# A change to a kernel

A Trainium2 kernel in raw Bass. Each change is traced through the code before it is run; then its result is given, and at the end why.

## The inputs

From the reference program:

~~~python
D_MODEL = 1024
BATCH = 1
SEQ = 512
DEPTH = 2
N_BRANCHES = 4
BRANCH_WIDTH = D_MODEL // 4
HEAD_DIM = 64
N_HEADS = BRANCH_WIDTH // HEAD_DIM
HGRN_CHUNK = 64
IDX_HEADS = 8
IDX_DIM = 32
TOPK_MAX = 256
Q_BLOCK = 128
ROPE_THETA = 10000.0
RWKV_W_LORA = 32
RWKV_A_LORA = 32
RWKV_V_LORA = 32
RWKV_G_LORA = 64
RWKV_COLS = 3 * BRANCH_WIDTH + RWKV_W_LORA + RWKV_A_LORA + RWKV_G_LORA
D_FF = 4 * D_MODEL
NORM_EPS = 1e-6
RWKV_GN_EPS = 64e-5
MASK_VALUE = -1e30
COL_SIZES = (
    BRANCH_WIDTH, BRANCH_WIDTH, BRANCH_WIDTH, BRANCH_WIDTH,
    BRANCH_WIDTH, BRANCH_WIDTH, BRANCH_WIDTH,
    IDX_HEADS * IDX_DIM, IDX_DIM, IDX_HEADS,
    RWKV_COLS,
    BRANCH_WIDTH, BRANCH_WIDTH, BRANCH_WIDTH, N_HEADS,
    N_BRANCHES * D_MODEL,
)
IN_COLS = sum(COL_SIZES)
kernel_name = 'hybrid_gated_hgrn2_dsa_rwkv7_fox'
F32 = jnp.float32
_drawn_inputs = setup_inputs
def setup_inputs(seed: int = 0) -> dict:
    key = jax.random.key(seed)
    ks = jax.random.split(key, 32)
    W = BRANCH_WIDTH
    def nrm(k, shape, scale):
        return scale * jax.random.normal(k, shape, F32)
    def gain(k, n):
        return 1.0 + nrm(k, (DEPTH, n), 0.02)
    return {
        'x': nrm(ks[0], (BATCH, SEQ, D_MODEL), 1.0),
        'norm_mix_pre': gain(ks[1], D_MODEL),
        'norm_mix_post': gain(ks[2], D_MODEL),
        'norm_mlp_pre': gain(ks[3], D_MODEL),
        'norm_mlp_post': gain(ks[4], D_MODEL),
        'w_in': nrm(ks[5], (DEPTH, D_MODEL, IN_COLS), D_MODEL ** -0.5),
        'w_branch': nrm(ks[6], (DEPTH, N_BRANCHES, W, D_MODEL), W ** -0.5),
        'w_out': nrm(ks[7], (DEPTH, D_MODEL, D_MODEL), D_MODEL ** -0.5),
        'hgrn_lb_logits': nrm(ks[8], (DEPTH, W), 1.0),
        'hgrn_norm_w': gain(ks[9], HEAD_DIM),
        'fox_f_bias': 2.0 + nrm(ks[10], (DEPTH, N_HEADS), 0.5),
        'rwkv_mu': jax.random.uniform(ks[11], (DEPTH, RWKV_COLS), F32),
        'rwkv_w0': -3.0 + nrm(ks[12], (DEPTH, W), 1.0),
        'rwkv_w2': nrm(ks[13], (DEPTH, RWKV_W_LORA, W), 0.5 * RWKV_W_LORA ** -0.5),
        'rwkv_a0': nrm(ks[14], (DEPTH, W), 0.5),
        'rwkv_a2': nrm(ks[15], (DEPTH, RWKV_A_LORA, W), RWKV_A_LORA ** -0.5),
        'rwkv_g2': nrm(ks[16], (DEPTH, RWKV_G_LORA, W), RWKV_G_LORA ** -0.5),
        'rwkv_k_k': 0.85 + nrm(ks[17], (DEPTH, W), 0.05),
        'rwkv_k_a': 1.0 + nrm(ks[18], (DEPTH, W), 0.05),
        'rwkv_r_k': nrm(ks[19], (DEPTH, N_HEADS, HEAD_DIM), 0.1),
        'rwkv_ln_w': gain(ks[20], W),
        'rwkv_ln_b': nrm(ks[21], (DEPTH, W), 0.02),
        'rwkv_v0': nrm(ks[22], (DEPTH - 1, W), 0.5),
        'rwkv_v1': nrm(ks[23], (DEPTH - 1, W, RWKV_V_LORA), W ** -0.5),
        'rwkv_v2': nrm(ks[24], (DEPTH - 1, RWKV_V_LORA, W), RWKV_V_LORA ** -0.5),
        'w_up': nrm(ks[25], (DEPTH, D_MODEL, D_FF), D_MODEL ** -0.5),
        'w_down': nrm(ks[26], (DEPTH, D_FF, D_MODEL), D_FF ** -0.5),
    }
def setup_inputs(seed=0):
    import zlib
    import numpy as np
    out = dict(_drawn_inputs(seed))
    spreads = {}
    factors = {'norm_mlp_pre': 2.72,
     'norm_mlp_post': 2.907,
     'hgrn_norm_w': 13.517,
     'rwkv_ln_w': 19.107,
     'rwkv_ln_b': 18.539,
     'norm_mix_post': 2.749,
     'fox_f_bias': 5.521,
     'rwkv_r_k': 4.058}
    for name, (base, spread) in spreads.items():
        noise = np.random.default_rng([zlib.crc32(name.encode()), seed]).standard_normal(out[name].shape)
        drawn = base * np.exp(spread * noise) if base else spread * noise
        out[name] = jnp.asarray(drawn.astype(out[name].dtype))
    for name, factor in factors.items():
        out[name] = (out[name] * factor).astype(out[name].dtype)
    return out
~~~

## The kernel

This version passes the check below. Parts that the changes do not touch are left out, as marked.

~~~python
import numpy as np
import concourse.bass as bass
from concourse import mybir
from contextlib import ExitStack
LAYERS, T, D = 2, 512, 1024
P = 128
KT = D // P
W = D // 4
HD = 64
H = W // HD
NT = T // P
FT = W // P
IH, IDIM, TOPK = 8, 32, min(256, T // 4)
# ... lines 14 to 19 left out
HT = T // 2
HALF = [slice(n * HT, (n + 1) * HT) for n in range(2)]
# ... lines 22 to 26 left out
SM_IK, SM_F, SM_IW = 0, 32, 64
# ... lines 28 to 78 left out
    at = 0
    def place(key, steps, limit):
        nonlocal at
        at = max(at, min(at + steps, END[INDEX[limit]]))
# ... lines 83 to 86 left out
        at = max(at, end)
# ... lines 88 to 150 left out
CC, _n = {}, 0
for name, n in (("ones", P), ("eps", 1), ("ident", P), ("blk", P), ("roth", P), ("roti", P), ("rep", P), ("reprot", P),
                ("cneg", P), ("slt", P), ("sle", P), ("sgt", P), ("sel", H), ("seg", T)):
    CC[name] = _n
# ... lines 155 to 158 left out
def constants():
# ... lines 160 to 176 left out
    sel = np.zeros((P, H))
# ... lines 178 to 194 left out
class Signal:
    def __init__(self, handle, name, per_layer):
        self.handle, self.name, self.per_layer, self.count = handle, name, per_layer, 0
    def at(self, layer, k):
        return self.handle, layer * self.per_layer + k
    def up(self, times=1):
        self.count += times
        return self.handle, 1
def trunk_kernel(nc, x_in, wproj, wmerge, wrest, par_in, con_in, mask_in, rope_in, out):
# ... lines 204 to 206 left out
    MUL, ADD, SUB = ALU.mult, ALU.add, ALU.subtract
    ctx = ExitStack()
    with ctx:
        def sb(name, shape, dt=f32):
            return ctx.enter_context(nc.sbuf_tensor(name, shape, dt))
        signals = []
        def signal(name, per_layer):
            signals.append(Signal(ctx.enter_context(nc.semaphore(name)), name, per_layer))
            return signals[-1]
        x = sb("x", [P, KT, T])
        hn = [sb(f"hn_{n}", [P, KT, T], f32r) for n in ("hi", "lo")]
        y = [sb(f"y_{n}", [P, 2, FT, T], f32r) for n in ("hi", "lo")]
        whi = sb("w_hi", [P, SLOTS, CH], f32r)
        wlo0 = nc.sbuf_base
        wraw = sb("w_raw", [P, SLOTS, CH])
        assert nc.sbuf_base == wlo0 + SLOTS * CH * 4
        wlo = nc.alloc_sbuf_tensor_at("w_lo", [P, SLOTS, CH], f32r, offset=wlo0)
# ... lines 224 to 228 left out
        slab0 = nc.sbuf_base
        slab = sb("slab", [P, 20, FT * T])
        assert nc.sbuf_base == slab0 + 20 * FT * T * 4
        wx = [nc.alloc_sbuf_tensor_at(f"wx_{n}", [P, 2, CH], dt, offset=slab0 + i * FT * T * 4)
# ... lines 233 to 242 stand in the diff
        rstd = sb("rstd", [P, T])
        small = sb("small", [P, T])
        iw = sb("iw", [P, NT, IH])
        st = sb("st", [P, FT, HD])
        lb = sb("lb", [P, 2, FT])
        col = sb("col", [P, 8, 8])
        rstd_t = sb("rstd_t", [P, NT])
        npre = sb("next_pre", [P, KT])
        v1st = sb("v1st", [P, FT, T])
        ps = [ctx.enter_context(nc.psum_tensor(f"bank{i}", [P, 512], f32)) for i in range(8)]
        def S(i, half=None):
            v = slab[:, i, :].rearrange("p (t n) -> p t n", t=FT)
            return v if half is None else v[:, half, :]
        def C(name, lo=0, hi=P, n=P):
            return con[lo:hi, CC[name]:CC[name] + n]
        def pcol(name, i=0, lo=0, hi=P):
            return par[lo:hi, PC[name] + i:PC[name] + i + 1]
        def gain_col(name, m):
            return npre[:, m:m + 1] if name == "npre" else pcol(name, m)
        def heads(ap):
            return ap.rearrange("p (h t) -> p h t", h=H)
        def over_heads(ap):
            return ap[:, None, :].to_broadcast([P, H, P])
# ... lines 266 to 269 left out
        def level_half(side, k, n, half):
            m = (side * len(LEVELS) + k) * P
            v = halves(msk[:, m:m + P], n, half)
            return v[:, None, :, :].to_broadcast([P, H, P // (2 * n), n])
        def level(side, k):
            m = (side * len(LEVELS) + k) * P
# ... lines 276 to 282 left out
        v2w = par[0:32, NPAR + 320:NPAR + 576]
        once = ctx.enter_context(nc.semaphore("tables_loaded"))
        ones_loaded = ctx.enter_context(nc.semaphore("ones_loaded"))
        par_first = ctx.enter_context(nc.semaphore("params_first_loaded"))
# ... lines 287 to 292 stand in the diff
        rope_in_ = signal("rope_loaded", 16)
        w_arrived = [ctx.enter_context(nc.semaphore(f"weights_arrived_{s}")) for s in range(SLOTS + 2)]
        par_loaded = signal("params_loaded", 32)
        x_tiles = signal("x_updated", 4 * KT)
        dense_done = signal("dense_done", UNITS)
        w_hi_done = signal("weights_hi_ready", CHUNKS)
        w_split = signal("weights_split", CHUNKS)
        act_took = signal("act_took_dense", ACT0)
# ... lines 301 to 307 stand in the diff
        o_sq = signal("out_squared", KT + 4)
        d_sq = signal("down_squared", KT + 4)
        out_half = signal("out_first_half_done", 4)
        down_half = signal("down_first_half_done", 4)
        down_half_took = signal("down_first_half_added", 4)
        sumsq = signal("sum_of_squares", 6)
# ... lines 314 to 319 stand in the diff
        h_hi = signal("h_hi_ready", 4 * KT)
        h_ready = signal("h_ready", 4 * KT)
        h_raw = signal("h_normalized_raw", KT)
        h_norm_hi = signal("h_normalized_hi", KT)
# ... lines 324 to 356 left out
        at_lg = signal("logits_ready", 32)
# ... lines 358 to 366 left out
        d_c = signal("d_cumulated", 1)
        d_bc = signal("d_cumulated_broadcast", H)
# ... lines 369 to 420 left out
        def _(sp):
# ... lines 422 to 427 left out
            def load_x(i):
                n, k0, k1 = X_PARTS[i]
                sp.dma_start(x[:, k0:k1, HALF[n]], x_rows[:, k0:k1, HALF[n]]).then_inc(x_loaded[i], 16)
# ... lines 431 to 441 left out
            sp.dma_start(con[:, NHEAD:NCON], con_in[:, NHEAD:NCON]).then_inc(once, 16)
# ... lines 443 to 473 left out
            for i in range(4):
                n, k0, k1 = i // 2, i % 2 * 4, i % 2 * 4 + 4
                sp.wait_ge(x_tiles.handle, LAYERS * 4 * KT + n * KT + k1)
                sp.dma_start(out_rows[:, k0:k1, HALF[n]], x[:, k0:k1, HALF[n]]).then_inc(stored, 16)
            sp.wait_ge(stored, 64)
        @block.tensor
        def _(pe):
            pe.wait_ge(ones_loaded, 16)
            pe.wait_ge(cleared, 1)
            mm = pe.matmul
            with pe.Fori(0, LAYERS) as L:
# ... lines 485 to 534 left out
                def enter():
                    for n in range(2):
                        for pair in range(2):
                            if n == 0:
                                pe.wait_ge(*w_split.at(L, 2 * pair + 2))
                            for k in range(KT):
                                if pair == 0:
                                    pe.wait_ge(*h_ready.at(L, n * KT + k + 1))
                                for d in (2 * pair, 2 * pair + 1):
                                    ins = product3(bank(d)[:, HALF[n]], weights(d, k), [v[:, k, HALF[n]] for v in u], k == 0, k == KT - 1)
                                    if n == 1 and k == KT - 1:
                                        ins.then_inc(*dense_done.up())
                                if (n, pair, k) == (1, 1, 3):
                                    pe.wait_ge(*entry_added.at(L, 1))
                                    mm(ps[5][:, :], C("ones"), xsq[:, 0, :]).then_inc(*sumsq.up())
                    step[0] = END[3]
                def half_sum(b, n, first, last, *terms):
                    for k, term in enumerate(terms):
                        ins = mm(ps[b][:, HALF[n]], C("ones"), term[:, HALF[n]], start=first and k == 0, stop=last and k == len(terms) - 1)
                    if last:
                        ins.then_inc(*sumsq.up())
                def attention(which, q, k, v, pt):
                    base = 16 * which
                    def logits(p):
# ... lines 559 to 563 left out
                        for side in range(2):
                            lo = side * HD
                            ins = mm(ps[4 + side][:, 0:n], q[lo:lo + HD, t, b * P:(b + 1) * P], k[lo:lo + HD, t, 0:n],
                                     start=True, stop=last)
                            if last:
# ... lines 569 to 575 stand in the diff
                            pe.wait_ge(*at_pt.at(L, base + i))
                        for j in range(i // H + 1):
                            ins = pe.transpose(ps[6][:, j * P:(j + 1) * P], S(6 + i % 4 // 2, i % 2)[:, j * P:(j + 1) * P],
                                               C("ident"))
                        ins.then_inc(*at_tr.up())
                    def outputs(p):
# ... lines 582 to 586 left out
                        for j in range(b + 1):
                            for side in range(2):
                                i, h = 2 * p + side, 2 * t + side
                                ins = mm(ps[7][side * HD:(side + 1) * HD, o0:o0 + P], v[:, j, h * HD:(h + 1) * HD],
# ... lines 591 to 612 left out
                def lora_out(i_, b):
                    lo = i_ // FT * 32
# ... lines 615 to 627 left out
                for lv in range(8):
                    dense(("a_level", lv))
                    pe.wait_ge(*a_ops.at(L, lv + 1))
                    for pair in (0, 2):
                        if lv:
                            pe.wait_ge(*a_sc_used.at(L, (lv - 1) * NT + pair + 2))
                        for i in range(4):
                            c, t = pair + i // 2, i % 2
                            cs = slice(c * P, (c + 1) * P)
                            for b in (pair, pair + 1):
                                lo = (b % 2) * HD
# ... lines 639 to 659 left out
                v_ = slab[:, 4, :].rearrange("p (c n) -> p c n", c=NT)
                kh_ = slab[:, 7, :].rearrange("p (c n) -> p c n", c=NT)
                pe.wait_ge(*act_took.at(L, TAKEN_BY["act"][INDEX[("ai", 1)]]))
                for c in range(NT):
# ... lines 664 to 667 left out
                    for t in range(FT):
                        for h in (2 * t, 2 * t + 1):
                            lo = (h % 2) * HD
# ... lines 671 to 676 left out
                    for h in range(H):
                        lo, t = (h % 2) * HD, h // 2
# ... lines 679 to 684 left out
                for t in range(FT):
                    mm(ps[4 + t][:, :], C("blk"), S(19, t), start=True, stop=True).then_inc(*a_ss.up())
# ... lines 687 to 693 left out
                for r, (src, t, con_name) in enumerate(((8, 0, "roth"), (8, 1, "roth"), (9, 0, "roth"), (9, 1, "roth"),
# ... lines 695 to 697 left out
                    mm(ps[4 + r % 2][:, :], C(con_name), S(src, t), start=True, stop=True).then_inc(*b_rot.up())
                    dense(("b_rope", r))
                mm(ps[6][:, :], C("rep", 0, IDIM), small[0:IDIM, :], start=True, stop=True).then_inc(*b_rep.up())
                pe.wait_ge(*b_rope.at(L, 5))
                mm(ps[4][:, :], C("reprot", 0, IDIM), small[0:IDIM, :], start=True, stop=True).then_inc(*b_rot.up())
# ... lines 703 to 706 left out
                for b in range(1, NT):
                    for t in range(2):
                        if n_ix:
                            pe.wait_ge(*b_relu.at(L, n_ix))
                        for j in range(4):
                            lo = j * IDIM
                            mm(ps[4 + j][:, 0:(b + 1) * P], S(11)[lo:lo + IDIM, t, b * P:(b + 1) * P],
                               S(0, 1)[lo:lo + IDIM, 0:(b + 1) * P], start=True, stop=True).then_inc(*b_ix.up())
# ... lines 715 to 737 left out
                for t in range(FT):
                    pe.wait_ge(*c_sq.at(L, t + 1))
                    mm(ps[4 + t][:, :], C("blk"), S(5, t), start=True, stop=True).then_inc(*c_ss.up())
                dense(("c_prep", 0))
                for t in range(FT):
                    pe.wait_ge(*c_vgs.at(L, 2))
                    pe.wait_ge(*c_bsq.at(L, 1 + t))
                    mm(ps[6 + t][:, :], C("blk"), S(0, t), start=True, stop=True).then_inc(*c_ss.up())
# ... lines 746 to 762 left out
                for c in range(NT):
                    cs = slice(c * P, (c + 1) * P)
                    for i, ops in ((0, ((BB, AA), (KK, AA))), (2, ((BB, RT), (KK, RT))), (4, ((AA, BB),))):
# ... lines 766 to 771 left out
                        for m, (a_, b_) in enumerate(ops):
                            for t in range(FT):
                                for side in range(2):
                                    lo = side * HD
# ... lines 776 to 809 left out
                    for t in range(FT):
                        for side in range(2):
                            lo = side * HD
# ... lines 813 to 830 left out
                    def pair(t):
                        for side in range(2):
                            h = 2 * t + side
                            yield slice(side * HD, side * HD + HD), slice(h * HD, (h + 1) * HD), slice(h * P, (h + 1) * P)
                    for t in range(FT):
                        ts_ = slice(t * P, (t + 1) * P)
                        for ls, hs, hp in pair(t):
                            mm(ps[6][ls, ts_], st[ls, t, :], RT[ls, t, cs], start=True, stop=False)
                        for ls, hs, hp in pair(t):
                            mm(ps[6][ls, ts_], U_[:, hs], RBm[:, hp], start=False, stop=False)
                        for ls, hs, hp in pair(t):
                            ins = mm(ps[6][ls, ts_], tm[2][:, c, hs], RKm[:, hp], start=False, stop=True)
                    ins.then_inc(*c_y.up())
                    for t in range(FT):
                        ts_ = slice(t * HD, (t + 1) * HD)
                        for ls, hs, hp in pair(t):
                            mm(ps[7][ls, ts_], tm[1][:, c, hs], U_[:, hs], start=True, stop=False)
                        for ls, hs, hp in pair(t):
                            ins = mm(ps[7][ls, ts_], tm[0][:, c, hs], tm[2][:, c, hs], start=False, stop=True)
# ... lines 850 to 853 left out
                for t in range(FT):
                    mm(ps[4 + t][:, :], C("blk"), S(3, t), start=True, stop=True).then_inc(*c_mean.up())
                dense(("c_norm", 0))
                for t in range(FT):
# ... lines 858 to 860 left out
                    mm(ps[6 + t][:, :], C("blk"), S(5, t), start=True, stop=True).then_inc(*c_var.up())
                dense(("c_norm", 1))
                for t in range(FT):
                    pe.wait_ge(*c_cen.at(L, 1))
                    mm(ps[4 + t][:, :], lora[64:128, t * P:(t + 1) * P], S(15, 0)[64:128, :], start=True, stop=True)\
                        .then_inc(*c_g.up())
# ... lines 867 to 876 stand in the diff
                attention(1, S(10), S(11), slab[:, 12, :].rearrange("p (c n) -> p c n", c=NT), 8)
                dense("branches")
                outs = INDEX[("out", 0)]
                o0 = CHUNK_OF[outs]
# ... lines 881 to 896 left out
                        ins = out_rows_of(m, k)
                    ins.then_inc(*dense_done.up())
                for n in range(2):
                    for m in range(4, KT):
                        if n == 0:
                            pe.wait_ge(*w_split.at(L, o0 + m + 1))
# ... lines 903 to 923 stand in the diff
                def ready(q, b, j):
                    pe.wait_ge(*w_split.at(L, q * 16 + (MLP_CHUNK0 + 16 * b + j + 1)))
                    pe.wait_ge(*dve_took.at(L, q * 16 + (DVE0 + 16 * b + j - 3)))
                def units(q, b, times, j0, j1):
                    for j in range(j0, j1):
                        ready(q, b, j)
                        for k in range(KT):
                            if j == 8:
                                pe.wait_ge(*u_ready.at(L, q * 8 + (8 * b + k + 1)))
                            ins = unit(q, b, j, k, hn if j < 8 else u)
                        ins.then_inc(*dense_done.up(times))
                for n in range(2):
                    for pair in range(2):
                        if n == 0:
                            pe.wait_ge(*w_split.at(L, MLP_CHUNK0 + 2 * pair + 2))
                        for k in range(KT):
                            if pair == 0:
                                pe.wait_ge(*h_ready.at(L, (2 + n) * KT + k + 1))
                            for j in (2 * pair, 2 * pair + 1):
                                ins = unit(0, 0, j, k, hn, HALF[n])
                                if n == 1 and k == KT - 1:
                                    ins.then_inc(*dense_done.up())
                            if (n, pair, k) == (0, 0, 2):
                                pe.wait_ge(*o_sq.at(L, 12))
                                half_sum(0, 1, False, True, tmp[:, 2, :], tmp[:, 3, :])
# ... lines 949 to 954 left out
                mm(ps[1][:, :], C("ones"), xsq[:, 0, :]).then_inc(*sumsq.up())
                units(0, last, 1, 11, 12)
                for n in range(2):
                    for j in range(12, 16):
                        if n == 0:
                            ready(0, last, j)
# ... lines 961 to 980 stand in the diff
        def _(act):
            fn = act.activation
            def link(ins, sig=act_step):
                ins.then_inc(*sig.up())
                act.wait_ge(*sig.at(L, sig.count))
            act.dma_start(par[:, 0:NPAR], par_in[0:1, :, 0:NPAR].rearrange("a p n -> (a p) n")).then_inc(par_first, 16)
            act.dma_start(con[:, 0:NHEAD], con_in[:, 0:NHEAD]).then_inc(ones_loaded, 16)
            act.preload_act_table(ACT.Ln)
            act.wait_ge(par_first, 16)
            def split_x(m, n, hi, gain):
                fn(hi[:, m, HALF[n]], x[:, m, HALF[n]], ACT.Copy, scale=gain_col(gain, m)).then_inc(*h_hi.up())
                return fn(xsq[:, m, HALF[n]], x[:, m, HALF[n]], ACT.Square)
            for n in range(2):
                for m in range(KT):
                    act.wait_ge(x_tiles.handle, n * KT + m + 1)
                    fn(u[0][:, m, HALF[n]], x[:, m, HALF[n]], ACT.Copy, scale=pcol("pre", m)).then_inc(h_hi.handle, 1)
# ... lines 997 to 999 left out
                    fn(xsq[:, m, HALF[n]], x[:, m, HALF[n]], ACT.Square).then_inc(in_sq.handle, 1)
            with act.Fori(0, LAYERS) as L:
# ... lines 1002 to 1068 left out
                def norm_hi(m):
                    act.wait_ge(*h_raw.at(L, m + 1))
                    fn(hn[0][:, m, :], tmp[:, m % 4, :], ACT.Copy).then_inc(*h_norm_hi.up())
                def norm_rstd(total, done, b, cols=slice(0, T), **bias):
                    act.wait_ge(*sumsq.at(L, total))
                    link(fn(rstd[:, cols], ps[b][:, cols], ACT.Ln, scale=1.0 / D, **bias))
                    fn(rstd[:, cols], rstd[:, cols], ACT.Exp, scale=-0.5).then_inc(*rstd_done.up())
# ... lines 1076 to 1238 left out
                X_, XT_, R_ = c_halves[4:7]
                for c in range(NT):
                    take(("c_mask", c, 1))
                    for k_ in range(11):
                        act.wait_ge(*c_xx.at(L, 11 * c + k_ + 1))
                        n = LEVELS[k_ // 2 + 1]
                        tgt, bk, side = (X_, 5, 0) if k_ % 2 == 0 and k_ < 10 else (XT_, 6, 1)
# ... lines 1246 to 1282 left out
                fn(s5, s5, ACT.Ln, bias=C("ones", SM_F, SM_F + H, 1)).then_inc(*d_ln.up())
                take(("d_prep", 0))
                for h in range(H):
                    act.wait_ge(*d_bc.at(L, h + 1))
# ... lines 1287 to 1292 left out
                def out_taken(m, n=None):
                    cols = slice(0, T) if n is None else HALF[n]
                    act.wait_ge(*(out_half.at(L, m - 3) if n == 0 else dense_done.at(L, outs + m + 1)))
                    if n == 0 and m > 4:
                        act.wait_ge(*added.at(L, m - 4))
# ... lines 1298 to 1300 left out
                    fn(tmp[:, m % 4, cols] if m else rstd[:, :], b_, ACT.Square).then_inc(*o_sq.up())
                    if n != 0:
                        fn(mix[:, m, cols], b_, ACT.Copy).then_inc(*act_took.up())
# ... lines 1304 to 1333 left out
                def square(m, n=None):
                    cols = slice(0, T) if n is None else HALF[n]
                    act.wait_ge(*(down_half_took.at(L, m - 3) if n == 0 else dve_took.at(L, DVE0 + 16 * (QUARTERS - 1) + 8 + m + 1)))
                    if n == 0 and m > 4:
                        act.wait_ge(*added.at(L, 3 + m - 4))
                    fn(tmp[:, m % 4, cols] if m else rstd[:, :], acc[:, m, cols], ACT.Square).then_inc(*d_sq.up())
# ... lines 1340 to 1344 left out
                def relu(q, b, j, times):
# ... lines 1346 to 1348 left out
                    fn(tmp[:, j % 4, :], ps[4 + j % 4][:, :], ACT.Relu).then_inc(*relu_done.up(times))
# ... lines 1350 to 1394 left out
        def _(pool):
# ... lines 1396 to 1403 left out
            with pool.Fori(0, LAYERS) as L:
# ... lines 1405 to 1412 left out
                def add_square(squares, j, m):
                    pool.wait_ge(*squares.at(L, m + 1))
                    if m > 1:
                        pool.wait_ge(*added.at(L, 3 * j + m - 1))
                    pool.tensor_tensor(rstd[:, :], rstd[:, :], tmp[:, m % 4, :], ADD).then_inc(*added.up())
                first_out = CHUNK_OF[INDEX[("out", 0)]]
                for c in range(AHEAD + 1, MLP_CHUNK0 + AHEAD + 1):
# ... lines 1420 to 1422 left out
                    for d in range(MLP0):
                        name, m, kind, _ = DENSE[d]
                        if kind == "br" and name != "branch0" and CHUNK_OF[d] == c - AHEAD - ((name, m // 4) == ("branch1", 0)):
                            pool.wait_ge(*product.at(L, TAKEN_BY["dve"][d]))
                            pool.tensor_tensor(acc[:, m, :], acc[:, m, :], tmp[:, m % 4, :], ADD).then_inc(*merged.up())
# ... lines 1428 to 1438 left out
                for j in range(16):
                    if 10 <= j < 13:
                        add_square(d_sq, 1, j - 9)
                    lo_ahead(0, QUARTERS - 1, j, 1)
                    if j < KT - 1:
                        if j:
                            pool.wait_ge(*xsummed.at(L, j))
                        pool.tensor_tensor(xsq[:, 0, :], xsq[:, 0, :], xsq[:, j + 1, :], ADD).then_inc(*xsummed.up())
        @block.vector
        def _(dve):
            tt, ts, stt = dve.tensor_tensor, dve.tensor_scalar, dve.scalar_tensor_tensor
            def link(ins, sig=dve_step):
                ins.then_inc(*sig.up())
                dve.wait_ge(*sig.at(L, sig.count))
            dve.wait_ge(cleared, 1)
            dve.wait_ge(par_first, 16)
            for i, (n, k0, k1) in enumerate(X_PARTS):
                dve.wait_ge(x_loaded[i], 16)
                dve.sem_inc(x_tiles.handle, k1 - k0)
                for m in range(k0, k1):
                    dve.wait_ge(h_hi.handle, n * KT + m + 1)
                    stt(u[1][:, m, HALF[n]], x[:, m, HALF[n]], pcol("pre", m), u[0][:, m, HALF[n]].bitcast(f32), MUL, SUB)\
                        .then_inc(h_ready.handle, 1)
                    for c in {(0, 0): (0,), (0, 7): (2,)}.get((n, m), ()):
                        dve.wait_ge(w_hi_done.handle, c + 1)
                        if c:
# ... lines 1465 to 1470 stand in the diff
            dve.wait_ge(masks_ready, 1)
            with dve.Fori(0, LAYERS) as L:
                def carry_wait():
                    dve.sem_inc(carrier, 1)
                def norm_raw(m):
                    if m >= 4:
                        dve.wait_ge(*h_norm.at(L, m - 3))
                    stt(tmp[:, m % 4, :], x[:, m, :], pcol("pre", m), rstd[:, :], MUL, MUL).then_inc(*h_raw.up())
                def norm_lo(m):
                    dve.wait_ge(*h_norm_hi.at(L, m + 1))
                    tt(hn[1][:, m, :], tmp[:, m % 4, :], hn[0][:, m, :].bitcast(f32), SUB).then_inc(*h_norm.up())
                def residual_enter(done, src, gain, part, split_gain, first, n, between={}):
                    cols = HALF[n]
                    dve.wait_ge(*rstd_done.at(L, done))
                    base = [0] * KT
                    def scale(m):
                        stt(src[:, m, cols], src[:, m, cols], pcol(gain, m), rstd[:, cols], MUL, MUL).then_inc(*dve_step.up())
                        base[m] = dve_step.count
                    def add(m):
                        dve.wait_ge(*dve_step.at(L, base[m]))
                        tt(x[:, m, cols], x[:, m, cols], src[:, m, cols], ADD).then_inc(*x_tiles.up())
                    def lo(m):
                        dve.wait_ge(*h_hi.at(L, first + m + 1))
                        stt(part[1][:, m, cols], x[:, m, cols], gain_col(split_gain, m), part[0][:, m, cols].bitcast(f32), MUL, SUB)\
                            .then_inc(*h_ready.up())
                    for m in range(KT + 2):
                        if m in between:
                            between[m]()
                        if m < KT:
                            scale(m)
                        if 0 < m <= KT:
                            add(m - 1)
                        if m > 1:
                            lo(m - 2)
                def split(src, hi, lo, sig):
                    link(dve.tensor_copy(hi, src))
                    tt(lo, src, hi.bitcast(f32), SUB).then_inc(*sig.up())
# ... lines 1508 to 1598 left out
                for lv in range(8):
                    for c in range(NT):
                        dve.wait_ge(*a_sc.at(L, lv * NT + c + 1))
                        if lv == 0:
                            tt(heads(AT[c]), heads(ps[4 + c][:, :]), over_heads(C("ident")), MUL).then_inc(*a_sc_used.up())
                        else:
                            carry_wait()
                            n_ = LEVELS[lv - 1]
                            dve.copy_predicated(halves(AT[c], n_, 1).rearrange("p (h b) n -> p h b n", h=H),
                                                level_half(0, lv - 1, n_, 1), packed(ps[4 + c][:, 0:256], n_)
                                                .rearrange("p (h b) n -> p h b n", h=H)).then_inc(*a_sc_used.up())
# ... lines 1610 to 1697 left out
                def softmax(which, bias, between=()):
# ... lines 1699 to 1710 left out
                    def masked(i):
# ... lines 1712 to 1714 left out
                        dve.wait_ge(*at_lg.at(L, base + i + 1))
# ... lines 1716 to 1782 left out
                dve.tensor_copy(heads(X_), over_heads(C("ident")))
                dve.tensor_copy(heads(XT_), over_heads(C("ident")))
                link(dve.tensor_copy(heads(PPs[1]), over_heads(C("ident"))))
                for c in range(NT):
# ... lines 1787 to 1806 left out
                    for lv in range(1, 7):
# ... lines 1808 to 1810 left out
                        dve.copy_predicated(halves(PPs[lv % 2], n, 0).rearrange("p (h b) n -> p h b n", h=H),
                                            level_half(1, lv, n, 0), packed(ps[4][:, 0:256], n)
                                            .rearrange("p (h b) n -> p h b n", h=H)).then_inc(*c_ppu.up())
                        link(dve.tensor_copy(heads(PPs[(lv + 1) % 2]), over_heads(C("ident"))))
                        gated(("c_level", c, lv, 1))
                    gated(("c_out", c, 1))
                    if c + 1 < NT:
                        dve.tensor_copy(heads(X_), over_heads(C("ident")))
                        dve.wait_ge(*c_u.at(L, c + 1))
                        dve.tensor_copy(heads(XT_), over_heads(C("ident")))
                    dve.wait_ge(*c_s.at(L, c + 1))
                    for t in range(FT):
                        ins = tt(st[:, t, :], st[:, t, :], ps[7][:, t * HD:(t + 1) * HD], ADD)
# ... lines 1824 to 1829 left out
                for t in range(FT):
                    ins = stt(S(3, t), ps[4 + t][:, :], -1.0 / HD, S(3, t), MUL, ADD)
                link(ins, c_cen)
                dve.wait_ge(*c_var.at(L, 2))
                for t in range(FT):
                    ins = ts(S(5, t), ps[6 + t][:, :], 1.0 / HD, GN_EPS, MUL, ADD)
# ... lines 1836 to 1838 left out
                for t in range(FT):
                    ins = ts(S(3, t), S(3, t), pcol("lnw", t), pcol("lnb", t), MUL, ADD)
                link(ins)
                link(tt(slab[:, 3, :], slab[:, 3, :], slab[:, 0, :], ADD))
# ... lines 1843 to 1848 left out
                split(S(3), y[0][:, 0, :, :], y[1][:, 0, :, :], y_ready)
                f_, t5, c5 = small[SM_F:SM_F + H, :], S(13, 0)[SM_F:SM_F + H, :], S(13, 1)[SM_F:SM_F + H, :]
                link(ts(f_, f_, pcol("foxb", 0, SM_F, SM_F + H), None, ADD))
                stt(t5, f_, -1.0, f_, MUL, ALU.max).then_inc(*d_abs.up())
                link(ts(f_, f_, 0.0, None, ALU.min))
                gated_to(END[INDEX[("branch2", 1)]])
# ... lines 1855 to 1862 stand in the diff
                softmax(1, lambda b, h, n: S(14 + h // 2, h % 2)[:, 0:n])
# ... lines 1864 to 1871 stand in the diff
                    r_ = tmp[:, m % 4, :]
                    dve.wait_ge(*relu_done.at(L, q * KT + (8 * b + m + 1)))
                    tt(r_, ps[4 + m % 4][:, :], r_, MUL).then_inc(*dve_took.up(times))
                    dve.wait_ge(*dve_took.at(L, q * 16 + (DVE0 + 16 * b + m + 1)))
# ... lines 1876 to 1878 left out
                def added_down(q, b, m, times):
                    dve.wait_ge(*dense_done.at(L, q * 16 + (MLP0 + 16 * b + 8 + m + 1)))
                    tt(acc[:, m, :], acc[:, m, :], ps[4 + m % 4][:, :], ADD).then_inc(*dve_took.up(times))
                def added_half(m, n):
                    cols = HALF[n]
                    dve.wait_ge(*(down_half.at(L, m - 3) if n == 0 else dense_done.at(L, MLP0 + 16 * (QUARTERS - 1) + 8 + m + 1)))
                    tt(acc[:, m, cols], acc[:, m, cols], ps[4 + m % 4][:, cols], ADD)\
                        .then_inc(*(down_half_took if n == 0 else dve_took).up())
# ... lines 1887 to 1895 left out
                dve.wait_ge(*sumsq.at(L, 4))
                v_ = xsq[:, 1, :]
                dve.wait_ge(*xsummed.at(L, KT - 1))
# ... lines 1899 to 1908 stand in the diff
def pack_weights(inputs):
    w_in, w_branch = np.asarray(inputs["w_in"]), np.asarray(inputs["w_branch"])
    w_out, w_up, w_down = (np.asarray(inputs[n]) for n in ("w_out", "w_up", "w_down"))
# ... lines 1912 to 1914 left out
    for l in range(LAYERS):
# ... lines 1916 to 1918 left out
        small[:, SM_F:SM_F + H] = wl[:, D_F:D_F + H]
# ... lines 1920 to 1933 left out
def pack_params(inputs):
    par = np.zeros((LAYERS, P, PAR), np.float32)
    a = {k: np.asarray(v) for k, v in inputs.items()}
    for l in range(LAYERS):
# ... lines 1938 to 1941 left out
        for name, key in (("pre", "norm_mix_pre"), ("post", "norm_mix_post"), ("mpre", "norm_mlp_pre"),
# ... lines 1943 to 1958 left out
def kernel(**inputs):
# ... lines 1960 to 1963 left out
    con, msk, rope = constants()
# ... lines 1965 to 1974 left out
~~~

## The check

Each version is built for the chip and then run in the instruction-level simulator with its race detector on. The run must end, and the outputs must be finite and agree with the reference within bounds. A version can fail by a data race, a semaphore race, a deadlock, NaN or inf, wrong values, a read of memory that it has not written, or a refusal by the build. The simulator fills memory that was never written with NaN and refuses most reads of bytes that still belong to an earlier tile. The race detector takes semaphore waits and drains, with what follows from them, as order. Queue order serves between TensorE's matmuls and transposes, except in the row-tile case below; on another engine it does not order a compute instruction's write after an earlier compute instruction's read, whatever the distance. It also counts as data races, when nothing orders them, two engines on one PSUM bank and 32-partition quadrant, reads included; two matmuls from different row tiles of one tiling mode into one bank and quadrant; and two Pool instructions in which different Q7 cores both read or both write the same 16 partitions, the cores being counted from each operand's start partition. A wait on an engine's compute instruction covers its earlier compute instructions. Most reads of SBUF or PSUM bytes last written under another tensor's name are refused, padding included.

## Change 1, to the kernel above

~~~diff
--- before.py
+++ after.py
@@ -233,10 +233,13 @@
               for n, dt, i in (("hi", f32r, 4), ("lo", f32r, 6), ("raw", f32, 6))]
         acc = slab[:, 16:20, :].rearrange("p a (t n) -> p (a t) n", n=T)
         mix = slab[:, 0:4, :].rearrange("p a (t n) -> p (a t) n", n=T)
+        cum = [nc.alloc_sbuf_tensor_at(f"cum_{n}", [P, T], f32r, offset=slab0 + (4 * FT + i) * T * 4) for i, n in enumerate(("hi", "lo"))]
         xsq = mix
         u = [nc.alloc_sbuf_tensor_at(f"u_{n}", [P, KT, T], f32r, offset=slab0 + (8 + 4 * i) * FT * T * 4)
              for i, n in enumerate(("hi", "lo"))]
         con = sb("con", [P, NCON])
+        tab_r = sb("tables_r", [P, 2 * P + H], f32r)
+        ident_r, cneg_r, sel_r = tab_r[:, 0:P], tab_r[:, P:2 * P], tab_r[:, 2 * P:2 * P + H]
         msk = sb("msk", [P, 2 * len(LEVELS) * P], u8)
         par = sb("par", [P, PAR])
         tmp = sb("tmp", [P, 4, T])
@@ -287,6 +290,7 @@
         masks_loaded = ctx.enter_context(nc.semaphore("masks_loaded"))
         x_loaded = [ctx.enter_context(nc.semaphore(f"x_loaded_{i}")) for i in range(4)]
         masks_ready = ctx.enter_context(nc.semaphore("masks_ready"))
+        tables_rounded = ctx.enter_context(nc.semaphore("tables_rounded"))
         cleared = ctx.enter_context(nc.semaphore("buffers_cleared"))
         carrier = ctx.enter_context(nc.semaphore("wait_carrier"))
         stored = ctx.enter_context(nc.semaphore("out_stored"))
@@ -301,7 +305,7 @@
         dve_took = signal("dve_took_dense", DVE0 + 16 * QUARTERS)
         relu_done = signal("relu_ready", 8 * QUARTERS)
         hid_hi = signal("hidden_hi_ready", 8 * QUARTERS)
-        dve_step = signal("dve_step", 193)
+        dve_step = signal("dve_step", 202)
         act_step = signal("act_step", 9)
         in_sq = signal("entry_squared", 2 * KT)
         entry_added = signal("entry_squares_added", 1)
@@ -314,6 +318,8 @@
         added = signal("squares_added", 6)
         xsummed = signal("x_squares_added", KT - 1)
         v_ready = signal("eps_term_ready", 1)
+        o_total = signal("out_squares_added", 3)
+        d_total = signal("down_squares_added", 2)
         rstd_done = signal("rstd_by_exp", 5)
         rstd_tr = signal("rstd_transposed", 1)
         rstd_col = signal("rstd_column_ready", 1)
@@ -569,7 +575,7 @@
                                 ins.then_inc(*at_lg.up())
                         if not last:
                             for side in range(2):
-                                mm(ps[4 + side][:, b * P:n], C("ident"), C("cneg"), start=False, stop=True).then_inc(*at_lg.up())
+                                mm(ps[4 + side][:, b * P:n], ident_r, cneg_r, start=False, stop=True).then_inc(*at_lg.up())
                     def transposed(i):
                         pe.wait_ge(*at_p.at(L, base + i + 1))
                         if i:
@@ -867,10 +873,12 @@
                 dense("D")
                 pe.wait_ge(*y_ready.at(L, 2))
                 dense(("d_prep", 0))
+                pe.wait_ge(tables_rounded, 1)
                 pe.wait_ge(*d_c.at(L, 1))
                 for h in range(H):
-                    mm(ps[4 + h][:, :], con[SM_F:SM_F + H, CC["sel"] + h:CC["sel"] + h + 1].to_broadcast([H, P]),
-                       S(13, 1)[SM_F:SM_F + H, :], start=True, stop=True).then_inc(*d_bc.up())
+                    one = sel_r[SM_F:SM_F + H, h:h + 1].to_broadcast([H, P])
+                    mm(ps[4 + h][:, :], one, cum[1][SM_F:SM_F + H, :], start=True, stop=False)
+                    mm(ps[4 + h][:, :], one, cum[0][SM_F:SM_F + H, :], start=False, stop=True).then_inc(*d_bc.up())
                 dense(("d_prep", 1))
                 pe.wait_ge(*d_bcu.at(L, H))
                 pe.wait_ge(*act_took.at(L, TAKEN_BY["act"][INDEX[("dv", 1)]]))
@@ -903,21 +911,14 @@
                         for k in range(KT):
                             ins = out_rows_of(m, k, HALF[n])
                         ins.then_inc(*(out_half if n == 0 else dense_done).up())
-                        if (n, m) == (0, 6):
+                        if (n, m) == (1, 4):
                             pe.wait_ge(*act_took.at(L, TAKEN_BY["act"][outs]))
-                            pe.wait_ge(*added.at(L, 3))
-                            pe.wait_ge(*o_sq.at(L, 5))
-                            half_sum(4, 0, True, False, rstd[:, :], tmp[:, 0, :])
-                        elif (n, m) == (0, 7):
-                            pe.wait_ge(*o_sq.at(L, 6))
-                            half_sum(4, 0, False, False, tmp[:, 1, :])
-                        elif (n, m) == (1, 4):
-                            pe.wait_ge(*o_sq.at(L, 8))
-                            half_sum(4, 0, False, True, tmp[:, 2, :], tmp[:, 3, :])
+                            pe.wait_ge(*o_total.at(L, 1))
+                            half_sum(4, 0, True, True, tmp[:, 0, :])
                         elif (n, m) == (1, 7):
                             pe.wait_ge(*act_took.at(L, TAKEN_BY["act"][outs + 4]))
-                            pe.wait_ge(*o_sq.at(L, 10))
-                            half_sum(0, 1, True, False, rstd[:, :], tmp[:, 0, :], tmp[:, 1, :])
+                            pe.wait_ge(*o_total.at(L, 3))
+                            half_sum(0, 1, True, False, tmp[:, 0, :])
                 def unit(q, b, j, k, src, cols=slice(0, T)):
                     return product3(ps[4 + j % 4][:, cols], weights(MLP_CHUNK0 + 16 * b + j, k), [v[:, k, cols] for v in src],
                                     k == 0, k == KT - 1)
@@ -961,20 +962,13 @@
                         for k in range(KT):
                             ins = unit(0, last, j, k, u, HALF[n])
                         ins.then_inc(*(down_half if n == 0 else dense_done).up())
-                        if (n, j) == (0, 14):
-                            pe.wait_ge(*v_ready.at(L, 1))
-                            pe.wait_ge(*added.at(L, 6))
-                            pe.wait_ge(*d_sq.at(L, 5))
-                            half_sum(0, 0, True, False, xsq[:, 1, :], rstd[:, :], tmp[:, 0, :])
-                        elif (n, j) == (0, 15):
-                            pe.wait_ge(*d_sq.at(L, 6))
-                            half_sum(0, 0, False, False, tmp[:, 1, :])
-                        elif (n, j) == (1, 12):
-                            pe.wait_ge(*d_sq.at(L, 8))
-                            half_sum(0, 0, False, True, tmp[:, 2, :], tmp[:, 3, :])
+                        if (n, j) == (1, 12):
+                            pe.wait_ge(*d_total.at(L, 1))
+                            half_sum(0, 0, True, True, xsq[:, 1, :])
                         elif (n, j) == (1, 15):
+                            pe.wait_ge(*d_total.at(L, 2))
                             pe.wait_ge(*d_sq.at(L, 11))
-                            half_sum(4, 1, True, False, xsq[:, 1, :], rstd[:, :], tmp[:, 0, :], tmp[:, 1, :], tmp[:, 2, :])
+                            half_sum(4, 1, True, False, xsq[:, 1, :], tmp[:, 1, :], tmp[:, 2, :])
                             pe.wait_ge(*d_sq.at(L, 12))
                             half_sum(4, 1, False, True, tmp[:, 3, :])
         @block.scalar
@@ -1465,6 +1459,9 @@
                             dve.wait_ge(w_split.handle, c)
                         tt(wchunk(1, SLOT[c]), wload(SLOT[c]), wchunk(0, SLOT[c]).bitcast(f32), SUB).then_inc(w_split.handle, 1)
             dve.wait_ge(once, ONCE)
+            dve.tensor_copy(ident_r, C("ident"))
+            dve.tensor_copy(cneg_r, C("cneg"))
+            dve.tensor_copy(sel_r, C("sel", n=H)).then_inc(tables_rounded, 1)
             dve.wait_ge(masks_loaded, 16)
             NM = 2 * len(LEVELS) * P
             dve.tensor_copy(msk[:, :], slab[:, 16:18, :].rearrange("p a n -> p (a n)")[:, 0:NM]).then_inc(masks_ready, 1)
@@ -1855,8 +1852,8 @@
                 dve.wait_ge(*d_ln.at(L, 1))
                 link(tt(t5, t5, f_, SUB))
                 carry_wait()
-                dve.tensor_tensor_scan(c5, C("ones", SM_F, SM_F + H, P)[:, 0:1].to_broadcast([H, T]), t5, 0.0, MUL, ADD)\
-                    .then_inc(*d_c.up())
+                link(dve.tensor_tensor_scan(c5, C("ones", SM_F, SM_F + H, P)[:, 0:1].to_broadcast([H, T]), t5, 0.0, MUL, ADD))
+                split(c5, *(v[SM_F:SM_F + H, :] for v in cum), d_c)
                 gated(("d_prep", 0))
                 gated(("d_prep", 1))
                 dve.wait_ge(*d_bcu.at(L, H))
@@ -1864,8 +1861,24 @@
                 gated("branches")
                 split_merged(KT - 2)
                 split_merged(KT - 1)
-                for n in range(2):
-                    residual_enter(2 + n, mix, "post", hn, "mpre", (2 + n) * KT, n)
+                def gather(total, n, k, sig):
+                    return tt(total[:, HALF[n]], total[:, HALF[n]], tmp[:, k, HALF[n]], ADD).then_inc(*sig.up())
+                t0 = tmp[:, 0, :]
+                dve.wait_ge(*added.at(L, 3))
+                dve.wait_ge(*o_sq.at(L, 5))
+                link(tt(t0[:, HALF[0]], t0[:, HALF[0]], rstd[:, HALF[0]], ADD))
+                for k in range(1, 4):
+                    dve.wait_ge(*o_sq.at(L, 5 + k))
+                    gather(t0, 0, k, o_total if k == 3 else dve_step)
+                    dve.wait_ge(*(o_total.at(L, 1) if k == 3 else dve_step.at(L, dve_step.count)))
+                dve.wait_ge(*o_sq.at(L, 9))
+                tt(t0[:, HALF[1]], t0[:, HALF[1]], rstd[:, HALF[1]], ADD).then_inc(*o_total.up())
+                def second_half():
+                    dve.wait_ge(*o_sq.at(L, 10))
+                    dve.wait_ge(*o_total.at(L, 2))
+                    gather(t0, 1, 1, o_total)
+                residual_enter(2, mix, "post", hn, "mpre", 2 * KT, 0, {5: second_half})
+                residual_enter(3, mix, "post", hn, "mpre", 3 * KT, 1)
                 dve.wait_ge(*acc0.at(L, 1))
                 carry_wait()
                 def hidden(q, b, m, times):
@@ -1899,10 +1912,20 @@
                 link(ts(v_, ps[1][:, :], 1.0 / D, EPS, MUL, ADD))
                 stt(v_, v_, EPS * D / P, v_, MUL, MUL).then_inc(*v_ready.up())
                 added_down(0, QUARTERS - 1, 3, 1)
-                for m in range(4, KT):
-                    added_half(m, 0)
+                dve.wait_ge(*added.at(L, 6))
+                dve.wait_ge(*v_ready.at(L, 1))
+                link(tt(v_, v_, rstd[:, :], ADD))
+                added_half(4, 0)
+                for k in range(4):
+                    if k < 3:
+                        added_half(5 + k, 0)
+                    dve.wait_ge(*d_sq.at(L, 5 + k))
+                    gather(v_, 0, k, d_total if k == 3 else dve_step)
+                    dve.wait_ge(*(d_total.at(L, 1) if k == 3 else dve_step.at(L, dve_step.count)))
                 added_half(4, 1)
                 added_half(5, 1)
+                dve.wait_ge(*d_sq.at(L, 9))
+                gather(v_, 1, 0, d_total)
                 residual_enter(4, acc, "mpost", u, "npre", 4 * KT, 0, {4: lambda: added_half(6, 1), 6: lambda: added_half(7, 1)})
                 residual_enter(5, acc, "mpost", u, "npre", 5 * KT, 1)
     return signals
~~~

### Trace

1. Hunks in order.
- a: adds `cum_hi`, `cum_lo`, [128, 512] f32r, placed at a fixed offset inside `slab`.
- b: adds `tab_r` [128, 260] f32r with views `ident_r`, `cneg_r`, `sel_r`.
- c: adds semaphore `tables_rounded`.
- d: `dve_step` per layer goes from 193 to 202.
- e: adds `o_total` (3) and `d_total` (2).
- f: the causal-mask matmul into `ps[4 + side]` takes `ident_r`, `cneg_r`.
- g: the D broadcast into `ps[4 + h]` becomes two matmuls from `cum` with `sel_r`, and PE waits on `tables_rounded`.
- h: PE out sums read only `tmp[:, 0, :]`, banks 4 and 0, after `o_total`.
- i: PE down sums read `xsq[:, 1, :]`, banks 0 and 4, after `d_total`.
- j: DVE copies the three tables before the loop.
- k: the scan is linked, then split into `cum`, with `d_c` on the lo part.
- l: DVE sums the out squares into `tmp[:, 0]`.
- m: DVE sums the down squares into `v_`.

2. Counts. New `dve_step` increments: scan link 1, `split` link 1, hunk l link 1 plus k = 1, 2 gives 3, hunk m link 1 plus k = 0, 1, 2 gives 4. The total is 9, and 193 + 9 = 202. `o_total` rises at k = 3, at the second-half add and in `second_half`: 3. `d_total` rises at k = 3 and in the last gather: 2. All agree.

3. Placement of `cum`. The offset is (8 + i) × 2048 bytes: 16384 and 18432, ending at 20480. One slab row is 4096 bytes, so `cum` covers row 4 exactly. `wx_hi` starts at row 4 under another name, and `slab[:, 4, :]` serves branch A. `cum` is written on partitions 32 to 35 only and read on the same partitions by PE after `d_c`, so its own read follows its own write. Is `wx_hi` live during d_prep, or is row 4 read later without a rewrite? The uses of `wx` and the size `CH` are left out. Space grows by 1040 bytes for `tab_r`, and the total cannot be formed.

4. Operands of hunks g, j, k. `split` writes f32r by `tensor_copy` and reads it back with `bitcast(f32)`. Both SBUF inputs of its `tt` start at partition 32, the same quadrant. The matmul operands `one` and `cum` both start at partition 32 with K = 4, M = 128, N = 512, one bank each, `start=True` then `start=False`. The stationary operand is f32r with step 0 along its columns; the Trainium skill does not say whether that form is accepted, so it stays open. The sum hi + lo restores `c5`.

5. Is `ident_r` ordered before its first read? PE waits on `tables_rounded` only in the D branch; `attention(0, …)` comes earlier, but only `attention(1, …)` reads `ident_r`. The copies precede the `masks_ready` increment on DVE, and DVE waits on `masks_ready` before its loop. A wait on an engine's compute instruction covers its earlier compute instructions, and PE then waits on in-loop DVE signals such as `a_sc_used`. The order holds.

6. Out sums, first half. ACT squares m = 0 into `rstd`, m = 1..3 into `tmp[1..3]` in full (`o_sq` 1 to 4). It then squares m = 4..7, half 0, into `tmp[0..3]` (`o_sq` 5 to 8), and half 1 (`o_sq` 9 to 12). Pool adds `tmp[1..3]` into `rstd` (`added` 1 to 3). DVE waits on `added` 3 and `o_sq` 5, adds `rstd`, then `tmp[1]`, `tmp[2]`, `tmp[3]` after `o_sq` 6, 7, 8, each chained by a wait. The total holds all eight squares. PE reads it at (1, 4) after `o_total` 1 and raises `sumsq`.

7. Out sums, second half. After `o_sq` 9 DVE adds `rstd` half 1 (`o_total` 2), and `second_half` adds `tmp[1]` after `o_sq` 10 (`o_total` 3). PE starts bank 0 half 1 at (1, 7); the unchanged line adds `tmp[2]`, `tmp[3]` after `o_sq` 12. Complete. Deadlock? `o_sq` 10 needs m = 5 half 1 from PE, issued before the (1, 7) wait. `rstd_done` 2 needs the sum at (1, 4), which needs only `o_sq` 8. No cycle appears if ACT reaches `o_sq` 9 and 10 without a later DVE signal; its call order is left out.

8. Overwrite of `rstd`. ACT writes half 0 after `sumsq`, which follows `o_total` 1, which follows the DVE read. It writes half 1 after the sum that follows `o_total` 3. Both are ordered.

9. Removed PE waits in hunk h: `added` 3 and `o_sq` 5, 6, 8, 10. All now arrive through `o_total`, but later than (0, 6). Bank 4's sum starts at (1, 4) behind the same `act_took` wait. No PE write between (0, 6) and (1, 4) is shown to have needed them.

10. Down sums. `v_` is written in full, and DVE waits on `v_ready` 1 and `added` 6 before adding `rstd`. `added` 4 to 6 need `d_sq` 2 to 4, which need `dve_took` for m ≤ 3, raised by `added_down(…, 3, 1)` just above. Pool reaches `add_square` at j = 10..12 among `lo_ahead` calls whose waits are left out. PE formerly waited on `added` 6 at (0, 14), after `ready` for j = 14, and DVE now waits earlier, before `added_half(4, 0)`. Does Pool depend on that? `added_half(·, 0)` raises only `down_half_took`. PE through j = 12..15 half 0 needs `dve_took` up to index j − 3 = 12, which is m = 3, already raised. So no printed wait closes a cycle.

11. Removed waits in hunk i: at (0, 14) `v_ready` 1, `added` 6 and `d_sq` 5, at (0, 15) `d_sq` 6, at (1, 12) `d_sq` 8. What did they order besides the sums? `d_sq` 5 follows `down_half_took` 1, which is DVE's read of `ps[4][:, HALF[0]]` in `added_half(4, 0)`. At (n, j) = (1, 12) PE writes `ps[4 + 12 % 4][:, HALF[1]]`, bank 4, all quadrants.

12. What does PE wait on before that write now? `ready` runs only for n = 0: `w_split` and `dve_took` up to m = 3. The wait on `d_total` 1 stands after the j = 12 unit of half 1, not before it. So the DVE read of bank 4 half 0 and the PE write of bank 4 half 1 are unordered. A chain through `w_split` is not visible: Pool's printed waits reach `d_sq` 4 only, and the loop lines are printed without a gap there. The Trainium skill, page "PSUM — Partial Sum Buffer", states that two engines on one bank and quadrant collide even on disjoint columns, and the check counts it. In time the clash is also plausible: DVE now stalls on `added` 6 before the read.

13. The other banks. j = 13, 14, 15 of half 1 write banks 5, 6, 7 after `d_total` 1, which follows `added_half(7, 0)`; these are ordered. Bank 4's sum at (1, 15) follows `d_total` 2, after `added_half(4, 1)`.

14. The same question for the out loop. The removed `o_sq` 5 wait ordered ACT's half-0 square of m = 4 before PE's half-1 write of m = 4. This corrects step 9: at (1, 4) `out_rows_of(4, k, HALF[1])` now runs before the `o_total` wait, and only `w_split` waits precede it. If both halves of m share one bank, which the left-out lines decide, ACT's read and PE's write may be unordered, earlier in the layer.

15. Weighing. Counts, sums and table order close. The build risk of the broadcast f32r operand and the overlap with `wx_hi` rest on unseen matter. The unordered DVE read and PE write of bank 4 at down (1, 12) follows from printed lines, and the out loop probably shows the same fault first. The forecast is a data race on a PSUM bank.

Verdict before the run: it fails with a data race (chance of passing: 10 in 100).

### Result

The version failed with a data race.

~~~text
PsumBankConflict: PSUM bank conflict (core 0): DVE READ(bank4) and the earlier PE WRITE(bank4) both use PSUM bank 4, partitions 0-31, and nothing orders them: the earlier instruction is PE instruction #5061 and engine DVE is only synchronized with PE instructions through #4978.
Prior Instruction I-9662 :  PE Matmult out=[dt.float32@bank4_set+256:[[512, 128], [1, 256]]] in=[dt.float32r@u_lo_56_set+1792:[[4096, 128], [1, 256]], dt.float32r@w_hi_set+384:[[4096, 128], [1, 128]]] start_tensor_calc=False stop_tensor_calc=False tile_size=(128, 128) tile_position=(0, 0) 
Current Instruction I-19437 : DVE TensorTensor wait:S[down_first_half_done]>=R[DVE_tmp_19434] out=[dt.float32@slab_set+18432:[[20480, 128], [1, 256]]] in=[dt.float32@slab_set+18432:[[20480, 128], [1, 256]], dt.float32@bank4_set:[[512, 128], [1, 256]]] op=AluOpType.add  update:S[down_first_half_added]++1
~~~

## Trying a fix

Steps 11 and 12 found it: the DVE read is `added_half(4, 0)`, slab offset 18432 being `acc` m = 4; the PE write, `bank4+256` with `u_lo` offset 1792, is unit (1, 12), k = 3. PE needs `down_half_took` 1 first; step 14's out-loop slip, if it is one, likewise needs `o_sq` 5.

~~~diff
--- before.py
+++ after.py
@@ -909,4 +909,6 @@
                         if n == 0:
                             pe.wait_ge(*w_split.at(L, o0 + m + 1))
+                        elif m == 4:
+                            pe.wait_ge(*o_sq.at(L, 5))
                         for k in range(KT):
                             ins = out_rows_of(m, k, HALF[n])
@@ -960,4 +962,6 @@
                         if n == 0:
                             ready(0, last, j)
+                        elif j == 12:
+                            pe.wait_ge(*down_half_took.at(L, 1))
                         for k in range(KT):
                             ins = unit(0, last, j, k, u, HALF[n])
~~~

Both waits stand before the first half-1 write, and the later banks are covered by `o_total` 1 and `d_total` 1. Neither awaited event needs a half-1 product, so no new cycle is seen, and no count changes. What remains is what the first fault hid: DVE waits on `d_sq` 9 before `residual_enter(4, ...)`, safe only if ACT squares m = 4 before splitting x; row 4 under `cum` may also clash. A pass is more likely than not. Chance of passing: 72 in 100.

The patched version passed the check.

The run confirms that two waits end the report; it was in the simulator, not on a chip. `down_half_took` 1 cures the shown fault; it holds PE's second half until DVE's bank 4 read, and what DVE waits for before that read, `added` 6 included, is done. The `o_sq` 5 wait rests on left-out bank lines and was not tested alone, so it may be more order than needed. The failing run reported nothing in the out loop, so neither run bears out that the out loop "likewise needs" it. The pass also removes the forecast's doubts about `d_sq` 9 and row 4, for this check. The whole change stays.

## Why change 1 failed

Two engines must not use one PSUM bank and quadrant at once, even on disjoint columns: the check counts it, and the Trainium skill, page "PSUM — Partial Sum Buffer", measures error 1004 and wrong read data on overlap. A chip could end so when the two coincide (not run). Before the change `pe.wait_ge(*d_sq.at(L, 5))` at (0, 14) protected these lines, since `square` waits on `down_half_took` 1 first. The change removed that wait, and the new wait on `d_total` 1 stands after the PE write.

The trace in hindsight. Steps 11 and 12 decided it, naming the removed `d_sq` 5 wait and the exact bank 4 pair.

Step 15's "the out loop probably shows the same fault first" did not hold: the message names the down loop, and the out loop, earlier in the layer, raised no report. Step 14 rested on left-out lines for the bank of `out_rows_of`; steps 3, 7 and 10 rested on left-out `wx` uses, ACT order and `lo_ahead` waits.

The patched version keeps the broadcast f32r operand and the placement of `cum`, which settles the doubts of steps 3 and 4 for the build and simulator only. The counts 202, 3 and 2 hold.

To carry over. When a wait is removed or moved later, list what else it ordered. Where a PSUM bank is filled in two column halves on the same quadrants, check that the write of the second half and the other engine's read of the first are still ordered.
